# A change to a kernel

A Trainium2 kernel in Tile for eight cores. Each change is traced through the code before it is run; then its result is given, and at the end why.

## The inputs

From the reference program:

~~~python
D_MODEL = 2048
BATCH = 1
SEQ = 256
DEPTH = 2
N_DIFF_HEADS = 4
DIFF_HEAD_DIM = 128
DIFF_V_DIM = 2 * DIFF_HEAD_DIM
N_DIFF_MAPS = 2 * N_DIFF_HEADS
Q_BLOCK = 128
N_RET_HEADS = 4
RET_KEY_DIM = 256
RET_V_DIM = 256
RET_CHUNK = 128
ROPE_BASE = 10000.0
NUM_BUCKETS = 32
MAX_DISTANCE = 128
POOL_WINDOWS = (2, 4, 8, 16)
N_POOL_GROUPS = 4
POOL_GROUP_DIM = D_MODEL // N_POOL_GROUPS
D_FF = 5632
CONV_WIDTH = 3
EPS = 1e-6
NEG_INF = -1e30
DIFF_QK_WIDTH = N_DIFF_HEADS * 2 * DIFF_HEAD_DIM
DIFF_V_WIDTH = N_DIFF_HEADS * DIFF_V_DIM
RET_QK_WIDTH = N_RET_HEADS * RET_KEY_DIM
RET_V_WIDTH = N_RET_HEADS * RET_V_DIM
IN_SPLITS = (DIFF_QK_WIDTH, DIFF_QK_WIDTH, DIFF_V_WIDTH,
             RET_QK_WIDTH, RET_QK_WIDTH, RET_V_WIDTH, RET_V_WIDTH)
IN_WIDTH = sum(IN_SPLITS)
MIX_WIDTH = DIFF_V_WIDTH + RET_V_WIDTH
N_PAR_LAYERS = (DEPTH + 1) // 2
N_POOL_LAYERS = DEPTH // 2
kernel_name = "hybrid_diffattn_retention_pool_convffn"
_drawn_inputs = setup_float32
def setup_float32(seed: int = 0) -> dict:
    key = jax.random.key(0)
    ks = jax.random.split(key, 20)
    f32 = jnp.float32
    nrm = lambda k, shape, s: jax.random.normal(k, shape, f32) * s
    return {
        "x": nrm(ks[0], (BATCH, SEQ, D_MODEL), 1.0),
        "rel_bias": nrm(ks[1], (NUM_BUCKETS, N_DIFF_MAPS), 0.5),
        "mix_norm": 1.0 + nrm(ks[2], (DEPTH, D_MODEL), 0.02),
        "ffn_norm": 1.0 + nrm(ks[3], (DEPTH, D_MODEL), 0.02),
        "final_norm": 1.0 + nrm(ks[4], (D_MODEL,), 0.02),
        "w_in": nrm(ks[5], (N_PAR_LAYERS, D_MODEL, IN_WIDTH), D_MODEL ** -0.5),
        "w_out": nrm(ks[6], (N_PAR_LAYERS, MIX_WIDTH, D_MODEL), MIX_WIDTH ** -0.5),
        "lam_q1": nrm(ks[7], (N_PAR_LAYERS, DIFF_HEAD_DIM), 0.1),
        "lam_k1": nrm(ks[8], (N_PAR_LAYERS, DIFF_HEAD_DIM), 0.1),
        "lam_q2": nrm(ks[9], (N_PAR_LAYERS, DIFF_HEAD_DIM), 0.1),
        "lam_k2": nrm(ks[10], (N_PAR_LAYERS, DIFF_HEAD_DIM), 0.1),
        "diff_subln": 1.0 + nrm(ks[11], (N_PAR_LAYERS, DIFF_V_DIM), 0.02),
        "pool_w": nrm(ks[12], (N_POOL_LAYERS, N_POOL_GROUPS, POOL_GROUP_DIM, POOL_GROUP_DIM), POOL_GROUP_DIM ** -0.5),
        "pool_scale": 1.0 + nrm(ks[13], (N_POOL_LAYERS, D_MODEL), 0.02),
        "w_up": nrm(ks[14], (DEPTH, D_MODEL, 2 * D_FF), D_MODEL ** -0.5),
        "conv_w": nrm(ks[15], (DEPTH, CONV_WIDTH, 2 * D_FF), CONV_WIDTH ** -0.5),
        "conv_b": nrm(ks[16], (DEPTH, 2 * D_FF), 0.01),
        "w_down": nrm(ks[17], (DEPTH, D_FF, D_MODEL), D_FF ** -0.5),
    }
def setup_float32(seed=0):
    import zlib
    import numpy as np
    out = dict(_drawn_inputs(seed))
    spreads = {}
    factors = {'ffn_norm': 3.319,
     'final_norm': 2.865,
     'lam_k1': 3.146,
     'lam_q2': 3.07,
     'diff_subln': 5.341,
     'pool_scale': 4.934,
     'conv_b': 6.905}
    for name, (base, spread) in spreads.items():
        noise = np.random.default_rng([zlib.crc32(name.encode()), seed]).standard_normal(out[name].shape)
        drawn = base * np.exp(spread * noise) if base else spread * noise
        out[name] = __import__('jax').numpy.asarray(drawn.astype(out[name].dtype))
    for name, factor in factors.items():
        out[name] = (out[name] * factor).astype(out[name].dtype)
    return out
def setup_inputs():
    return {k: jnp.asarray(v).astype(jnp.bfloat16) for k, v in setup_float32(0).items()}
~~~

## The kernel

This version passes the check below. Parts that the changes do not touch are left out, as marked.

~~~python
import math
import ml_dtypes
import numpy as np
import concourse.bass as bass
import concourse.tile as tile
from concourse import mybir
C8 = ("core_a", "core_b", "hbm")
GROUPS = [list(range(8))]
BF = mybir.dt.bfloat16
F32 = mybir.dt.float32
ALU = mybir.AluOpType
ACT = mybir.ActivationFunctionType
AX = mybir.AxisListType
ET = mybir.EngineType
D = 2048
KB = 16
FPC = 704
DFF = 5632
EPS = 1e-6
# ... lines 20 to 36 left out
def _consts():
    tok = np.arange(128)
    ident = np.eye(128)
    flip = np.eye(128)[::-1]
    sel = (tok[:, None] % 16 == np.arange(16)[None, :]).astype(np.float64)
# ... lines 42 to 44 left out
    pb = np.zeros((128, 4, 3, 128))
    for g, w in enumerate(WINDOWS):
        for half in range(2):
            t = np.arange(128) + 128 * half
            cnt = np.minimum(t + 1.0, float(w))
            src = np.arange(128)[:, None] + 128 * half
# ... lines 51 to 77 left out
def kernel(tc: tile.TileContext, ins: dict, outs: list) -> None:
    nc = tc.nc
    pid = nc.partition_id()
    C = {k: nc.inline_tensor(v, name="cst_" + k) for k, v in _consts().items()}
# ... lines 82 to 90 left out
def _emit(tc, nc, pid, C, ins, outs, wp, cp, ap, ps, dp):
    V, A, G, PE, SP = nc.vector, nc.scalar, nc.gpsimd, nc.tensor, nc.sync
    early = tc.sbuf_pool(name="ep", bufs=1)
    ep = early.__enter__()
    turn = [0]
    def acc(name, shape=(128, 512), dt=F32):
        turn[0] += 1
        return ps.tile(list(shape), dt, name=name, tag=f"acc{turn[0] % 4}", bufs=1)
    def ups(name):
        return ps.tile([128, 2, 256], F32, name=name, tag="u", bufs=2)
    def tps(name, shape=(128, 512), dt=F32):
        return ps.tile(list(shape), dt, name=name, tag="t", bufs=2)
    xb = [[ap.tile([128, D], BF, name=f"x{t}_{i}") for i in range(2)] for t in range(2)]
    x1, x2, xf = ([xb[t][i % 2] for t in range(2)] for i in range(3))
    x0 = [ep.tile([128, D], BF, name=f"x0_{t}") for t in range(2)]
    rbuf = [ap.tile([128, D], BF, name=f"rbuf{t}") for t in range(2)]
    h1r = [ap.tile([128, 256], BF, name=f"h1r{t}") for t in range(2)]
    yr = [ap.tile([128, 512], BF, name=f"yr{t}") for t in range(2)]
    own = [ap.tile([128, D], BF, name=f"own{t}") for t in range(2)]
    shared = rbuf + h1r + yr + x1 + x2
    ctx = tc.collective(replica_groups=GROUPS, shared_outs=[b[:] for b in shared], sems=20)
    cx = ctx.__enter__()
    sem = list(cx.sems)
    def exch(buf, src, **pat):
        s = sem.pop(0)
        inc = cx.remote_dma_broadcast_einops(buf, src, remote_sem=s, **pat)
        cx.wait_inc(s, inc, acquire=[buf])
    def send_part(buf, part, c0=0, c1=D):
        exch(buf[:, c0:c1], part[:, c0:c1], rearrange="R (S p) f -> S (R p) f")
    def send_rows(buf, rows):
        exch(buf, rows, repeat="R p f -> S (R p) f")
    wis = [wp.tile([128, 4 * 1408], BF, name=f"wi{q}", tag="wa", bufs=8) for q in range(4)]
    tails = [w[:, 5120:5632] for w in wis]
# ... lines 124 to 132 stand in the diff
        held = 0
        for prev, n in reversed(loads):
            if held >= ahead:
                tc.add_manual_dep(d.ins, prev.ins.name,
                                  mybir.DependencyInfo(mybir.DependencyClass.Sync, mybir.DependencyReason.DATA),
                                  reason="limits the loads queued ahead of an exchange")
                break
            held += n
        loads.append((d, size))
        return d
    def load_x(t):
        for c in range(2):
# ... lines 145 to 161 stand in the diff
    A.dma_start(out=rb[:], in_=ins["rel_bias"][:, :])
    f2 = [ep.tile([128, 2, 256], F32, name=f"f2{t}") for t in range(2)]
    mk = f2[1][0:2].rearrange("p a b -> p (a b)")[:, 0:384]
    A.dma_start(out=mk, in_=C["mask"][:, :])
    cw = scr[0][0:8, 0:1408]
    for src, r0, r1 in ((ins["conv_w"][:, :, :].rearrange("l t f -> (l t) f"), 0, 6), (ins["conv_b"][:, :], 6, 8)):
        G.dma_start(out=cw[r0:r1, 0:704], in_=src[:, bass.ds(pid * FPC, 704)])
        G.dma_start(out=cw[r0:r1, 704:768], in_=src[:, bass.ds(pid * FPC + DFF + 640, 64)])
        G.dma_start(out=cw[r0:r1, 768:1408], in_=src[:, bass.ds(pid * FPC + DFF, 640)])
    for t in range(2):
        G.memset(own[t][:], 0.0)
    wd0 = [wp.tile([128, 2, D], BF, name=f"wd0_{q}") for q in range(3)]
    G.memset(wd0[2][64:128, 1, :], 0.0)
    def load_rope(t):
        SP.dma_start(out=rope[:, :, t * 128:(t + 1) * 128], in_=C["rope"][:, :].rearrange("p (s t) -> p s t", s=2)[:, :, t * 128:(t + 1) * 128])
        SP.dma_start(out=dec[:, t, :], in_=C["dec"][:, bass.ds(pid * 256 + t * 128, 128)])
    wi, wo = [], []
    for q in range(4):
        w = wis[q]
        v = w[:, 0:4096].rearrange("p (k s c) -> p k s c", k=4, s=4)
        for k in range(4):
            src = ins["w_in"][0, (4 * q + k) * 128:(4 * q + k + 1) * 128, :].rearrange("p (s c) -> p s c", c=1024)
            src = src[:, bass.ds((pid // 4) * 3, 4), bass.ds((pid % 4) * 256, 256)]
            wdma = SP.dma_start(out=v[:, k], in_=src)
            if 4 * q + k == 13:
                rope = ep.tile([128, 2, 256], F32, name="rope")
                dec = ep.tile([128, 2, 128], F32, name="dec")
                load_rope(0)
        wi.append(v)
        wo.append(w[:, 4096:5120].rearrange("p (k c) -> p k c", k=2))
        if q == 0:
            load_x(1)
    ones = cp.tile([128, 128], F32, name="ones")
    V.memset(ones[:], 1.0)
# ... lines 196 to 202 stand in the diff
            V.tensor_tensor(out=out, in0=in_, in1=g.unsqueeze(2).to_broadcast([128, g.shape[1], n]), op=ALU.mult)
        else:
            for k in range(g.shape[1]):
                A.activation(out[:, k, :], in_[:, k, :], ACT.Copy, scale=g[:, k:k + 1])
    def rstd_col(name, parts, eps, p=128):
        s = cp.tile([128, 1], F32, name=name + "_s")
        r = cp.tile([128, 1], F32, name=name + "_r")
        b = parts[1] if len(parts) == 2 else 0.0
        V.tensor_scalar(out=s[0:p], in0=parts[0], scalar1=b, scalar2=eps, op0=ALU.add, op1=ALU.add)
        G.tensor_tensor(out=r[0:p], in0=s[0:p], in1=mhalf[0:p, :], op=ALU.pow)
        return r
    RB = {}
    def row_rstd(l, t, x):
# ... lines 216 to 224 stand in the diff
        return r, dg
    def row_bcast(l, t, dg):
        if l not in RB:
            RB[l] = ap.tile([128, 256], F32, name=f"RB{l}", tag="RB", bufs=2)
        p = tps(f"rbp{l}{t}", (128, 128))
        PE.matmul(p[:, :], ones[:], dg[:], start=True, stop=True)
        A.activation(RB[l][:, t * 128:(t + 1) * 128], p[:], ACT.Copy)
    hT = {}
    def transpose_in(l, t, x, g, q, eng, pool):
        if l not in hT:
            hT[l] = [ap.tile([128, 4, 256], BF, name=f"hT{l}_{i}", tag=f"hT{i}", bufs=2) for i in range(4)]
        tp = pool(f"tr{l}{t}{q}")
        for k in range(4):
            kb = 4 * q + k
            PE.transpose(tp[:, k, :], x[:, kb * 128:(kb + 1) * 128], ident)
        mul_g(eng, hT[l][q][:, :, t * 128:(t + 1) * 128], tp[:], g[:, 4 * q:4 * q + 4], 128)
    def tp_t(name):
        return tps(name, (128, 4, 128), BF)
    def tp_u(name):
# ... lines 244 to 255 stand in the diff
    PB = [acc(f"PB{i}") for i in range(2)]
    pqk, pgv = {}, {}
    for t, P in enumerate((PA, PB)):
        pqk[t] = P[0][:].rearrange("p (s m c) -> p s m c", s=2, m=2)
        pgv[t] = P[1][:]
    def proj(t, kb):
        w = wi[kb // 4][:, kb % 4]
        h = hT[-1][kb // 4][:, kb % 4, t * 128:(t + 1) * 128]
        st, sp = kb == 0, kb == 15
        for s in range(2):
            for m in range(2):
                PE.matmul(pqk[t][:, s, m, :], w[:, s, m * 128:(m + 1) * 128], h, start=st and s == 0 and m == 0, stop=sp, skip_group_check=True)
        for m in range(2):
            PE.matmul(pgv[t][:, m * 128:(m + 1) * 128], w[:, 3, m * 128:(m + 1) * 128], h, start=st and m == 0, stop=sp, skip_group_check=True)
        PE.matmul(pgv[t][:, 256:512], h, w[:, 2, :], start=False, stop=sp, skip_group_check=True)
    bd = [None]
    def bias_row():
        bps = ps.tile([2, 384], F32, name="bps", tag="t", bufs=2)
        PE.matmul(bps[:, :], rb[:, :], oh, start=True, stop=True)
        bv = scr[1][0:2, 512:896]
# ... lines 276 to 288 stand in the diff
                PE.transpose(cps[:, b, :], cw[:, b * 128:(b + 1) * 128], ident[0:8, 0:8])
# ... lines 290 to 304 stand in the diff
        SP.dma_start(out=TB[:, m, :], in_=bass.AP(bda.tensor, bda.offset + m * 384, [[1, 128], [1, 256]]))
    lamv = tails[1].rearrange("p (a b) -> p a b", a=4)
    for n, nm in enumerate(("lam_q1", "lam_k1", "lam_q2", "lam_k2")):
        SP.dma_start(out=lamv[:, n, :], in_=ins[nm][0:1, :].to_broadcast([128, 128]))
    load_rope(1)
# ... lines 310 to 324 stand in the diff
                v = wd0[q][:]
            else:
                w = wp.tile([128, 4 * 1408], BF, name=f"wd{l}_{q}", tag="wa", bufs=8)
                v = w[:, 0:2 * D].rearrange("p (k c) -> p k c", k=2)
            if q == 2 and l == 1:
                G.memset(v[64:128, 1, :], 0.0)
# ... lines 331 to 347 stand in the diff
        ls = cp.tile([128, 2], F32, name="ls")
        for n in range(2):
            V.scalar_tensor_tensor(out=lj[:], in0=lamv[:, 2 * n, :], scalar=1.0, in1=lamv[:, 2 * n + 1, :], op0=ALU.mult, op1=ALU.mult, accum_out=ls[:, n:n + 1])
        le = cp.tile([128, 2], F32, name="le")
        A.activation(le[:], ls[:], ACT.Exp)
        V.tensor_scalar(out=nlam[:], in0=le[:, 1:2], scalar1=le[:, 0:1], scalar2=LAM_INIT, op0=ALU.subtract, op1=ALU.subtract)
    RBx = RB[-1]
    ro = [cp.tile([128, 1], F32, name=f"ro{t}") for t in range(2)]
    mT = [ep.tile([128, 2, 128], BF, name=f"mT{t}") for t in range(2)]
    kq = [[ep.tile([128, 2, 128], BF, name=f"{n}{t}") for t in range(2)] for n in "kq"]
    vv = [ep.tile([128, 256], BF, name=f"vv{t}") for t in range(2)]
    am = [ep.tile([128, 256], BF, name=f"am{t}") for t in range(2)]
    at = [ep.tile([128, 2, 128], BF, name=f"at{t}") for t in range(2)]
    oj = ap.tile([128, 1024], BF, name="oj", tag="ja", bufs=1)[:, 0:256]
    cl = [cp.tile([128, 8], F32, name=f"cl{t}") for t in range(2)]
    def sl(t):
# ... lines 364 to 370 stand in the diff
        mp = tps(f"{nm}mp{t}", (128, 2, 128))
        op_ = tps(f"{nm}op{t}", (128, 256))
        n = t + 1
        for m in range(2):
            for j in range(n):
                PE.matmul(mp[:, m, :], vv[j][:, m * 128:(m + 1) * 128], at[t][:, j, :], start=j == 0, stop=j == n - 1)
        for j in range(n):
# ... lines 378 to 383 stand in the diff
        A.activation(vv[t][:], pgv[t][:, 256:512], ACT.Copy, scale=rx[t][:])
        if t == 0:
            pb_(0, 2)
        n = 128 * (t + 1)
        sp_ = ups(f"sp{t}")
        for m in range(2):
            PE.matmul(sp_[:, m, 0:n], flip, TB[:, m, 256 - n:256], start=True, stop=False, skip_group_check=True)
            for j in range(t + 1):
                PE.matmul(sp_[:, m, sl(j)], kq[1][t][:, m, :], kq[0][j][:, m, :], start=False, stop=True, skip_group_check=True)
        V.tensor_reduce(out=cl[t][:, 0:2], in_=sp_[:, :, 0:n], axis=AX.X, op=ALU.max, negate=True)
        for m in (1, 0):
            A.activation(f2[t][:, m, 0:n], sp_[:, m, 0:n], ACT.Exp, bias=cl[t][:, m:m + 1], accum_out=cl[t][:, 4 + m:5 + m])
        if t == 0:
            pb_(2, 5)
    def d_rest(t):
        if t == 0:
            lambda_col()
        n = 128 * (t + 1)
        c = cl[t]
        V.reciprocal(c[:, 3:4], c[:, 5:6])
        V.scalar_tensor_tensor(out=c[:, 3:4], in0=c[:, 4:5], scalar=c[:, 3:4], in1=nlam[:], op0=ALU.mult, op1=ALU.mult)
        V.scalar_tensor_tensor(out=am[t][:, 0:n], in0=f2[t][:, 1, 0:n], scalar=c[:, 3:4], in1=f2[t][:, 0, 0:n], op0=ALU.mult, op1=ALU.add)
        V.tensor_scalar(out=c[:, 6:7], in0=c[:, 4:5], scalar1=c[:, 4:5], scalar2=EPS / (1.0 - LAM_INIT) ** 2, op0=ALU.mult, op1=ALU.mult)
        atp = tps(f"atp{t}", (128, 2, 128), BF)
        for j in range(t + 1):
            PE.transpose(atp[:, j, :], am[t][:, sl(j)], ident)
        if t == 0:
            pb_(5, 6)
        V.tensor_copy(at[t][:, 0:t + 1, :], atp[:, 0:t + 1, :])
        mp = attend(t, "d", 1.0 / (16.0 * (1.0 - LAM_INIT)))
        if t == 0:
# ... lines 415 to 421 stand in the diff
        mc, ms = f2[t][:, :, 0:128], f2[t][:, :, 128:256]
        A.activation(vv[t][:], pgv[t][:, 256:512], ACT.Copy, scale=rx[t][:])
        for s, dst in ((1, kq[0][t]), (0, kq[1][t])):
            V.tensor_tensor(out=mc, in0=pqk[t][:, s], in1=cr[:, 0:1, :].to_broadcast([128, 2, 128]), op=ALU.mult)
            V.tensor_tensor(out=ms, in0=pqk[t][:, s], in1=cr[:, 1:2, :].to_broadcast([128, 2, 128]), op=ALU.mult)
            G.tensor_tensor(out=dst[:, 0, :], in0=mc[:, 0, :], in1=ms[:, 1, :], op=ALU.subtract)
            V.tensor_tensor(out=dst[:, 1, :], in0=mc[:, 1, :], in1=ms[:, 0, :], op=ALU.add)
        V.tensor_tensor(out=mc, in0=pgv[t][:, 0:256].rearrange("p (m c) -> p m c", m=2), in1=rb_(t), op=ALU.mult)
        A.activation(ms, mc, ACT.Silu)
        if t == 0:
            pb_(0, 4)
        sp_ = ups(f"rsp{t}")
        for s in range(t + 1):
            for m in range(2):
                PE.matmul(sp_[:, s, 0:128], kq[0][t - s][:, m, :], kq[1][t][:, m, :], start=m == 0, stop=m == 1)
        V.tensor_tensor(out=at[t][:, 0:t + 1, :], in0=sp_[:, 0:t + 1, 0:128], in1=dec[:, 0:t + 1, :], op=ALU.mult)
        if t == 1:
            pass
    def r_rest(t):
        if t == 0:
            pb_(4, 5)
        mp = tps(f"rmp{t}", (128, 2, 128))
        op_ = tps(f"rop{t}", (128, 256))
        n = t + 1
        for m in range(2):
            for s in range(n):
                PE.matmul(mp[:, m, :], vv[t - s][:, m * 128:(m + 1) * 128], at[t][:, s, :], start=s == 0, stop=s == n - 1)
        for s in range(n):
            PE.matmul(op_[:, :], at[t][:, s, :], vv[t - s][:], start=s == 0, stop=s == n - 1)
        A.activation(oj, op_[:, :], ACT.Square, scale=1.0 / 16.0, accum_out=cl[t][:, 2:3])
        if t == 0:
# ... lines 453 to 459 stand in the diff
        part = part_tile(f"po{t}")
        for n in range(4):
            p = acc(f"o{t}{n}")
            for k in range(2):
                PE.matmul(p[:], mT[t][:, k, :], wo[n][:, k, :], start=k == 0, stop=k == 1)
            V.scalar_tensor_tensor(out=part[:, n * 512:(n + 1) * 512], in0=p[:], scalar=ro[t][:], in1=x0[t][:, n * 512:(n + 1) * 512],
                                   op0=ALU.mult, op1=ALU.add)
        send_part(rbuf[t], part)
    def evac_part(dst, n, psum, res):
        V.scalar_tensor_tensor(out=dst[:, n * 512:(n + 1) * 512], in0=res[:, n * 512:(n + 1) * 512], scalar=0.125,
                               in1=psum[:], op0=ALU.mult, op1=ALU.add)
    def sum_rows(name, buf):
        tiles = []
        for n in range(4):
            p = acc(f"{name}_sum{n}", (16, 512))
            PE.matmul(p[:, :], sel, buf[:, n * 512:(n + 1) * 512], start=True, stop=True)
            tiles.append(p)
        return tiles
    def evac_rows(dst, tiles):
        for n in range(4):
            if n % 2 == 0:
                A.activation(dst[0:16, n * 512:(n + 1) * 512], tiles[n][:, :], ACT.Copy)
            else:
                V.tensor_copy(dst[0:16, n * 512:(n + 1) * 512], tiles[n][:, :])
    turn[0] = 4
    with tc.If(pid < 4) as cmp:
        d_scores(0)
        d_rest(0)
# ... lines 488 to 493 stand in the diff
        p = ps.tile([128, 512], F32, name=f"o0{n}", tag=f"acc{1 + n % 2}", bufs=1)
        for k in range(2):
            PE.matmul(p[:], mT[0][:, k, :], wo[n][:, k, :], start=k == 0, stop=k == 1)
        V.scalar_tensor_tensor(out=part[:, n * 512:(n + 1) * 512], in0=p[:], scalar=ro[0][:], in1=x0[0][:, n * 512:(n + 1) * 512],
# ... lines 498 to 515 stand in the diff
    lp = late.__enter__()
# ... lines 517 to 528 stand in the diff
        u = ups(f"u{l}{t}{j}")
        for s, b in enumerate([j, 6 + j] if j < 5 else [5]):
            for kb in range(16):
                PE.matmul(u[:, s, 0:n], wu[l][kb // 4][:, kb % 4, b * 128:(b + 1) * 128],
                          hT[l][kb // 4][:, kb % 4, lo:lo + n], start=kb == 0, stop=kb == 15)
        return u
    def up_a(l, t, j, u):
        lo, n = (0, 128) if t == 0 else (126, 130)
        blocks = [j, 6 + j] if j < 5 else [5]
        nb = len(blocks)
        us = lp.tile([128, 2, 130], F32, name=f"us{l}{t}{j}", tag="us", bufs=2)
        V.tensor_tensor(out=us[:, 0:nb, 0:n], in0=u[:, 0:nb, 0:n], in1=RB[l][:, lo:lo + n].unsqueeze(1).to_broadcast([128, nb, n]), op=ALU.mult)
        h = n - 128
# ... lines 542 to 547 left out
    def up_b(l, t, j, us, ys):
        h = 0 if t == 0 else 2
        blocks = [j, 6 + j] if j < 5 else [5]
        for d in (1, 2):
            for s, b in enumerate(blocks):
# ... lines 553 to 555 left out
                src = us[:, s, h + a - d:h + 128 - d]
                if d == 2 and s == 0 and len(blocks) == 2:
                    z = lp.tile([128, 128], F32, name=f"z{l}{t}{j}", tag="z", bufs=2)
                    A.activation(z[:, a:128], src, ACT.Copy, scale=tap)
                    G.tensor_tensor(out=y[:, a:128], in0=y[:, a:128], in1=z[:, a:128], op=ALU.add)
                else:
                    V.scalar_tensor_tensor(out=y[:, a:128], in0=src, scalar=tap, in1=y[:, a:128], op0=ALU.mult, op1=ALU.add)
        act = actb[t]
        if j < 5:
            A.activation(ys[1][:], ys[1][:], ACT.Silu)
            G.tensor_tensor(out=act[:, j, :], in0=ys[1][:], in1=ys[0][:], op=ALU.mult)
        else:
            sgt = lp.tile([128, 128], F32, name=f"sg{l}{t}{j}", tag="z", bufs=2)
# ... lines 569 to 599 stand in the diff
            j = lp.tile([16, 512], BF, name=f"{name}j{n}", tag=f"pj{n == 3}", bufs=1)
            if n == 3:
                o = own[t][0:16, n * 512:(n + 1) * 512]
                V.tensor_copy(o, tiles[n][:, :])
                V.scalar_tensor_tensor(out=j[:], in0=o, scalar=1.0 / D, in1=o, op0=ALU.mult, op1=ALU.mult, accum_out=s4[:, n:n + 1])
            else:
                A.activation(j[:], tiles[n][:, :], ACT.Square, scale=D ** -0.5, accum_out=s4[:, n:n + 1])
        s1 = cp.tile([16, 1], F32, name=f"{name}1")
# ... lines 608 to 617 stand in the diff
        for n in range(4):
            if n % 2 == 0:
                V.tensor_scalar(out=h1[:, n * 512:(n + 1) * 512], in0=tiles[n][:, :], scalar1=r[0:16], scalar2=None, op0=ALU.mult)
            else:
                A.activation(h1[:, n * 512:(n + 1) * 512], tiles[n][:, :], ACT.Copy, scale=r[0:16])
        exch(h1r[t][:], h1[:], rearrange="R p (S f) -> S (R p) f")
    def pool_own(t):
        for n in range(3):
            A.activation(own[t][0:16, n * 512:(n + 1) * 512], head[t][0][n][:, :], ACT.Copy)
    pT = {}
    def pool_mid(t):
        pp = tps(f"plp{t}", (128, 2, 128))
        for j in range(2):
            if t == 1:
                PE.matmul(pp[:, j, :], h1r[0][:, j * 128:(j + 1) * 128], pb[:, 2, :], start=True, stop=False)
            PE.matmul(pp[:, j, :], h1r[t][:, j * 128:(j + 1) * 128], pb[:, t, :], start=t == 0, stop=True)
        pT[t] = lp.tile([128, 2, 128], BF, name=f"pT{t}")
        mul_g(V, pT[t][:], pp[:], g_mix1, 128)
    def pool_proj(t):
# ... lines 637 to 643 stand in the diff
        tiles = []
        for g in range(4):
            p = ps.tile([16, 512], F32, name=f"x2p{t}{g}", tag="ut"[g // 2], bufs=2)
            PE.matmul(p[:, :], i16, own[t][:, g * 512:(g + 1) * 512], start=True, stop=False)
            tiles.append(p)
        for g in range(4):
            PE.matmul(tiles[g][:, :], selg[g], yr[t][:], start=False, stop=True)
# ... lines 651 to 683 stand in the diff
~~~

## The check

Each version is built for the chip and then run in the instruction-level simulator with its race detector on. The run must end, and the outputs must be finite and agree with the reference within bounds. A version can fail by a data race, a semaphore race, a deadlock, NaN or inf, wrong values, a read of memory that it has not written, or a refusal by the build. The simulator fills memory that was never written with NaN and refuses most reads of bytes that still belong to an earlier tile. Tile gives a tile its slot at its first write; tiles of one tag take their slots in the order in which the code first writes them, while other ready work may be reordered; a deadlock over slots is found when the kernel is built.

## Change 1, to the kernel above

~~~diff
--- before.py
+++ after.py
@@ -124,9 +124,13 @@
     wz = tails[0]
     V.memset(wz, 0.0)
     scr = [ap.tile([128, D], BF, name=f"scr{i}", tag="part", bufs=2) for i in range(2)]
-    loads = []
+    loads, hold = [], []
     def wload(out, in_, ahead=800000):
         d = SP.dma_start(out=out, in_=in_)
+        if hold:
+            tc.add_manual_dep(d.ins, hold.pop().ins.name,
+                              mybir.DependencyInfo(mybir.DependencyClass.Sync, mybir.DependencyReason.DATA),
+                              reason="behind an exchange")
         size = 2
         for n in out.shape:
             size *= n
@@ -145,17 +149,18 @@
             SP.dma_start(out=x0[t][:, c * 1024:(c + 1) * 1024],
                          in_=ins["x"][0, t * 128:(t + 1) * 128, c * 1024:(c + 1) * 1024])
     cb = cp.tile([128, 352], BF, name="cb")
+    gn0 = ep.tile([16, 128], BF, name="gn0")
+    gn = ep.tile([64, 128], BF, name="gn")
+    V.memset(gn[:], 0.0)
+    A.dma_start(out=gn0[:], in_=ins["mix_norm"][0, :].rearrange("(k d) -> k d", d=128))
     A.dma_start(out=cb[:], in_=C["cb"][:, :])
     ident, flip, sel = cb[:, 0:128], cb[:, 128:256], cb[:, 256:272]
     selg = [cb[:, 272 + 16 * g:288 + 16 * g] for g in range(4)]
     i16 = cb[:, 336:352]
     load_x(0)
-    gn = ep.tile([64, 128], BF, name="gn")
-    V.memset(gn[:], 0.0)
-    A.dma_start(out=gn[0:16, :], in_=ins["mix_norm"][0, :].rearrange("(k d) -> k d", d=128))
-    A.dma_start(out=gn[16:48, :], in_=ins["ffn_norm"][:, :].rearrange("l (k d) -> (l k) d", d=128))
-    A.dma_start(out=gn[48:50, :], in_=ins["mix_norm"][1, bass.ds(pid * 256, 256)].rearrange("(k d) -> k d", d=128))
-    A.dma_start(out=gn[50:52, :], in_=ins["diff_subln"][0, :].rearrange("(k d) -> k d", d=128))
+    A.dma_start(out=gn[0:32, :], in_=ins["ffn_norm"][:, :].rearrange("l (k d) -> (l k) d", d=128))
+    A.dma_start(out=gn[32:34, :], in_=ins["mix_norm"][1, bass.ds(pid * 256, 256)].rearrange("(k d) -> k d", d=128))
+    A.dma_start(out=gn[34:36, :], in_=ins["diff_subln"][0, :].rearrange("(k d) -> k d", d=128))
     oh = scr[1][0:32, 0:384]
     A.dma_start(out=oh, in_=C["oh"][:, :])
     rb = ep.tile([32, 2], BF, name="rb")
@@ -196,7 +201,7 @@
     mhalf = cp.tile([128, 1], F32, name="mhalf")
     V.memset(mhalf[:], -0.5)
     warm = ups("warm")
-    for i in range(8):
+    for i in range(10):
         PE.matmul(warm[:].rearrange("p a b -> p (a b)"), wz[:, 0:128], wz, start=True, stop=True)
     def mul_g(eng, out, in_, g, n):
         if eng is V:
@@ -216,9 +221,13 @@
         name = f"rs{l}{t}"
         s2 = cp.tile([128, 2], F32, name=name + "_ss")
         ja = ap.tile([128, 1024], BF, name=name + "_ja", tag="ja", bufs=1)
-        jv = ap.tile([128, 1024], BF, name=name + "_jv", tag="jv", bufs=1)
-        A.activation(ja[:], x[:, 0:1024], ACT.Square, scale=D ** -0.5, accum_out=s2[:, 0:1])
-        V.scalar_tensor_tensor(out=jv[:], in0=x[:, 1024:2048], scalar=1.0 / D, in1=x[:, 1024:2048], op0=ALU.mult, op1=ALU.mult, accum_out=s2[:, 1:2])
+        if l < 0:
+            jv = ap.tile([128, 1024], BF, name=name + "_jv", tag="jv", bufs=1)
+            V.scalar_tensor_tensor(out=jv[:], in0=x[:, 1024:2048], scalar=1.0 / D, in1=x[:, 1024:2048], op0=ALU.mult, op1=ALU.mult, accum_out=s2[:, 1:2])
+            A.activation(ja[:], x[:, 0:1024], ACT.Square, scale=D ** -0.5, accum_out=s2[:, 0:1])
+        else:
+            for i in range(2):
+                A.activation(ja[:], x[:, i * 1024:(i + 1) * 1024], ACT.Square, scale=D ** -0.5, accum_out=s2[:, i:i + 1])
         r = rstd_col(name, [s2[:, 0:1], s2[:, 1:2]], EPS)
         dg = ap.tile([128, 128], F32, name=name + "_dg", tag="dg", bufs=2)
         V.tensor_scalar(out=dg[:], in0=ident, scalar1=r[:], scalar2=None, op0=ALU.mult)
@@ -244,12 +253,14 @@
         return ps.tile([128, 4, 128], BF, name=name, tag="u", bufs=2)
     def tp_a(name):
         return acc(name, (128, 4, 128), BF)
-    gps = tps("gps", (128, 64), BF)
-    PE.transpose(gps[:, :], gn[:, :], ident[0:64, 0:64])
+    gps = tps("gps", (128, 16), BF)
+    PE.transpose(gps[:, :], gn0[:, :], ident[0:16, 0:16])
+    g_mix0 = cp.tile([128, 16], F32, name="gmix0")
+    V.tensor_copy(g_mix0[:], gps[:, :])
+    g_mix0 = g_mix0[:]
     gcol = cp.tile([128, 64], F32, name="gcol")
-    V.tensor_copy(gcol[:], gps[:, :])
-    g_mix0, g_ffn = gcol[:, 0:16], [gcol[:, 16:32], gcol[:, 32:48]]
-    g_mix1, g_sub = gcol[:, 48:50], gcol[:, 50:52]
+    g_ffn = [gcol[:, 0:16], gcol[:, 16:32]]
+    g_mix1, g_sub = gcol[:, 32:34], gcol[:, 34:36]
     for q in range(4):
         transpose_in(-1, 0, x0[0], g_mix0, q, V if q < 3 else A, tp_t if q < 2 else tp_u)
     PA = [acc(f"PA{i}") for i in range(2)]
@@ -276,13 +287,18 @@
         V.tensor_tensor(out=bv, in0=bps[:, :], in1=mk, op=ALU.add)
         bd[0] = dp.tile([2, 384], BF, name="bd")
         A.dma_start(out=bd[0][:], in_=bv)
+    rx = [None, None]
+    dgx = [None, None]
     for kb in range(16):
         proj(0, kb)
         if kb == 1:
             bias_row()
         if kb == 2:
-            rx = [None, None]
-            rx[0], dg0 = row_rstd(-1, 0, x0[0])
+            rx[0], dgx[0] = row_rstd(-1, 0, x0[0])
+        if kb == 3:
+            g2 = tps("gps2", (128, 64), BF)
+            PE.transpose(g2[:, :], gn[:, :], ident[0:64, 0:64])
+            V.tensor_copy(gcol[:], g2[:, :])
         if kb == 4:
             cps = ps.tile([128, 11, 8], BF, name="cps", tag="u", bufs=2)
             for b in range(11):
@@ -290,15 +306,18 @@
             cc = cp.tile([128, 11, 8], F32, name="cc")
             A.activation(cc[:], cps[:], ACT.Copy)
         if kb == 5:
-            row_bcast(-1, 0, dg0)
-        if kb in (6, 8, 10, 12):
-            q = (kb - 6) // 2
-            transpose_in(-1, 1, x0[1], g_mix0, q, V if q % 2 == 0 else A, tp_t)
+            row_bcast(-1, 0, dgx[0])
+            V.tensor_scalar(out=x0[0][:], in0=x0[0][:], scalar1=0.125, scalar2=None, op0=ALU.mult)
+        if 6 <= kb <= 9:
+            transpose_in(-1, 1, x0[1], g_mix0, kb - 6, V if kb % 2 == 0 else A, tp_t)
+        if kb == 10:
+            rx[1], dgx[1] = row_rstd(-1, 1, x0[1])
         if kb == 12:
-            rx[1], dg1 = row_rstd(-1, 1, x0[1])
-    row_bcast(-1, 1, dg1)
-    for t in range(2):
-        V.tensor_scalar(out=x0[t][:], in0=x0[t][:], scalar1=0.125, scalar2=None, op0=ALU.mult)
+            V.tensor_scalar(out=x0[1][:], in0=x0[1][:], scalar1=0.125, scalar2=None, op0=ALU.mult)
+        if kb == 13:
+            row_bcast(-1, 1, dgx[1])
+        if 12 <= kb:
+            proj(1, kb - 12)
     TB = tails[2].rearrange("p (a b) -> p a b", a=2)
     bda = bd[0][:]
     for m in range(2):
@@ -310,15 +329,16 @@
     for n in range(4):
         wload(wo[n], ins["w_out"][0, :, n * 512:(n + 1) * 512].rearrange("(k p) c -> p k c", p=128))
     wu, wd = [], []
-    def load_up(l):
+    def up_tiles(l):
         tiles = [wp.tile([128, 4 * 1408], BF, name=f"wu{l}_{q}", tag="wa", bufs=8) for q in range(4)]
         tiles = [w[:].rearrange("p (k c) -> p k c", k=4) for w in tiles]
-        for dst, n, off in ((0, 384, 0), (768, 384, DFF), (384, 320, 384), (704, 64, DFF + 640), (1152, 256, DFF + 384)):
-            for q in range(4):
-                src = ins["w_up"][l, q * 512:(q + 1) * 512, :].rearrange("(k p) c -> p k c", p=128)
-                wload(tiles[q][:, :, dst:dst + n], src[:, :, bass.ds(pid * FPC + off, n)])
         wu.append(tiles)
-    def load_down(l):
+    def load_up(l, a=0, b=20, ahead=800000):
+        pieces = [(q, p) for p in ((0, 384, 0), (768, 384, DFF), (384, 320, 384), (704, 64, DFF + 640), (1152, 256, DFF + 384)) for q in range(4)]
+        for q, (dst, n, off) in pieces[a:b]:
+            src = ins["w_up"][l, q * 512:(q + 1) * 512, :].rearrange("(k p) c -> p k c", p=128)
+            wload(wu[l][q][:, :, dst:dst + n], src[:, :, bass.ds(pid * FPC + off, n)], ahead)
+    def load_down(l, ahead=800000):
         tiles = []
         for q in range(3):
             if l == 0:
@@ -331,17 +351,11 @@
             for k in range(2):
                 kk = 2 * q + k
                 n = 128 if kk < 5 else 64
-                wload(v[0:n, k, :], ins["w_down"][l, kk * 128:kk * 128 + n, :])
+                wload(v[0:n, k, :], ins["w_down"][l, kk * 128:kk * 128 + n, :], ahead)
             tiles.append(v)
         wd.append(tiles)
-    load_up(0)
-    load_down(0)
-    pw = wp.tile([128, 2, 512], BF, name="pw")
-    wload(pw[:], ins["pool_w"][0, 0, :, :].rearrange("(k p) c -> p k c", p=128))
-    pb = cp.tile([128, 3, 128], BF, name="pb")
-    wload(pb[:], C["pb"][:, bass.ds((pid // 2) * 384, 384)].rearrange("p (s t) -> p s t", s=3))
-    psc = cp.tile([128, 512], BF, name="psc")
-    wload(psc[:], ins["pool_scale"][0:1, :].to_broadcast([128, 512]))
+    up_tiles(0)
+    load_up(0, 0, 6)
     nlam = cp.tile([128, 1], F32, name="nlam")
     def lambda_col():
         lj = ep.tile([128, 128], F32, name="lj")
@@ -364,7 +378,7 @@
         return slice(t * 128, (t + 1) * 128)
     def pb_(a, b):
         for kb in range(a, b):
-            proj(1, kb)
+            proj(1, kb + 4)
     def rb_(t):
         return RBx[:, sl(t)].unsqueeze(1).to_broadcast([128, 2, 128])
     def attend(t, nm, square_scale):
@@ -378,6 +392,8 @@
             PE.matmul(op_[:, :], at[t][:, j, :], vv[j][:], start=j == 0, stop=j == n - 1)
         A.activation(oj, op_[:, :], ACT.Square, scale=square_scale, accum_out=cl[t][:, 2:3])
         return mp
+    def rstd_pow(t):
+        G.tensor_tensor(out=ro[t][:], in0=cl[t][:, 7:8], in1=mhalf[:], op=ALU.pow)
     def d_scores(t):
         V.tensor_tensor(out=kq[0][t][:], in0=pqk[t][:, 1], in1=rb_(t), op=ALU.mult)
         V.scalar_tensor_tensor(out=kq[1][t][:], in0=pqk[t][:, 0], scalar=128.0 ** -0.5, in1=rb_(t), op0=ALU.mult, op1=ALU.mult)
@@ -415,7 +431,6 @@
             pb_(6, 7)
         mul_g(V, mT[t][:], mp[:], g_sub, 128)
         V.tensor_scalar(out=c[:, 7:8], in0=c[:, 2:3], scalar1=c[:, 6:7], scalar2=None, op0=ALU.add)
-        G.tensor_tensor(out=ro[t][:], in0=c[:, 7:8], in1=mhalf[:], op=ALU.pow)
     def r_scores(t):
         cr = rope[:, :, sl(t)]
         V.tensor_tensor(out=cr, in0=cr, in1=rb_(t), op=ALU.mult)
@@ -453,7 +468,6 @@
             pb_(5, 7)
         V.tensor_tensor(out=mT[t][:], in0=mp[:], in1=f2[t][:, :, 128:256], op=ALU.mult)
         V.tensor_scalar(out=cl[t][:, 7:8], in0=cl[t][:, 2:3], scalar1=EPS, scalar2=None, op0=ALU.add)
-        G.tensor_tensor(out=ro[t][:], in0=cl[t][:, 7:8], in1=mhalf[:], op=ALU.pow)
     def part_tile(name):
         return ap.tile([128, D], BF, name=name, tag="part", bufs=2)
     def out_proj(t):
@@ -488,6 +502,7 @@
     with cmp.Else():
         r_scores(0)
         r_rest(0)
+    rstd_pow(0)
     turn[0] = 4
     part = part_tile("po0")
     for n in range(4):
@@ -498,18 +513,30 @@
                                op0=ALU.mult, op1=ALU.add)
         pb_(7 + n, 8 + n)
     send_part(rbuf[0], part)
-    pb_(11, 16)
+    hold.append(cx.last_trigger)
+    load_up(0, 6, 12)
+    pb_(11, 12)
+    def sum_own0():
+        evac_rows(own[0], sum_rows("e10", rbuf[0]))
     with tc.If(pid < 4) as cmp:
         d_scores(1)
+        sum_own0()
+        d_rest(1)
     with cmp.Else():
         r_scores(1)
-    tiles = sum_rows("e10", rbuf[0])
-    evac_rows(own[0], tiles)
+        sum_own0()
+        r_rest(1)
     send_rows(x1[0][:], own[0][0:16, :])
-    with tc.If(pid < 4) as cmp:
-        d_rest(1)
-    with cmp.Else():
-        r_rest(1)
+    hold.append(cx.last_trigger)
+    load_up(0, 12, 20)
+    load_down(0)
+    pw = wp.tile([128, 2, 512], BF, name="pw")
+    wload(pw[:], ins["pool_w"][0, 0, :, :].rearrange("(k p) c -> p k c", p=128))
+    pb = cp.tile([128, 3, 128], BF, name="pb")
+    wload(pb[:], C["pb"][:, bass.ds((pid // 2) * 384, 384)].rearrange("p (s t) -> p s t", s=3))
+    psc = cp.tile([128, 512], BF, name="psc")
+    wload(psc[:], ins["pool_scale"][0:1, :].to_broadcast([128, 512]))
+    rstd_pow(1)
     out_proj(1)
     early.__exit__(None, None, None)
     late = tc.sbuf_pool(name="lp", bufs=1, reuse_waits="tile")
@@ -517,12 +544,13 @@
     actb = [lp.tile([128, 6, 128], BF, name=f"act{i}") for i in range(2)]
     for i in range(2):
         G.memset(actb[i][64:128, 5, :], 0.0)
-    load_up(1)
+    up_tiles(1)
+    load_up(1, ahead=390000)
     fng = lp.tile([16, D], BF, name="fng")
     SP.dma_start(out=fng[:], in_=ins["final_norm"][:].rearrange("(a d) -> a d", a=1).to_broadcast([16, D]))
     def norm_T(l, t, x):
         for q in range(4):
-            transpose_in(l, t, x, g_ffn[l], q, V if q < 3 else A, tp_t if q < 2 else tp_a)
+            transpose_in(l, t, x, g_ffn[l], q, V, tp_t if q < 2 else tp_a)
         return row_rstd(l, t, x)[1]
     def up_mm(l, t, j):
         lo, n = (0, 128) if t == 0 else (126, 130)
@@ -569,31 +597,40 @@
             A.activation(sgt[0:64, :], ys[0][64:128, :], ACT.Silu)
             G.tensor_tensor(out=act[0:64, 5, :], in0=sgt[0:64, :], in1=ys[0][0:64, :], op=ALU.mult)
     def up_half(l, t, dg, between):
-        us = [up_mm(l, t, 0), up_mm(l, t, 1)]
+        us = []
+        def mm(j):
+            us.append(up_mm(l, t, j))
+            for f in between.get((j, 0), ()):
+                f()
+        mm(0)
+        mm(1)
         row_bcast(l, t, dg)
         pend = None
         for j in range(6):
             if j >= 2:
-                us.append(up_mm(l, t, j))
+                mm(j)
             new = up_a(l, t, j, us[j])
             if pend:
                 up_b(l, t, j - 1, *pend)
             pend = new
-            for f in between.get(j, ()):
+            for f in between.get((j, 1), ()):
                 f()
         up_b(l, t, 5, *pend)
-    def down(l, t, res, buf, mid=None):
+    def down(l, t, res, buf, mid=None, pieces=1):
         part = part_tile(f"pd{l}{t}")
         p = [acc(f"dn{l}{t}{n}") for n in range(4)]
-        for ks in (range(0, 4), range(4, 6)):
+        for ks in (range(0, 2), range(2, 4), range(4, 6)):
             for n in range(4):
                 for k in ks:
                     PE.matmul(p[n][:], actb[t][:, k, :], wd[l][k // 2][:, k % 2, n * 512:(n + 1) * 512], start=k == 0, stop=k == 5)
                 if k == 5:
                     evac_part(part, n, p[n], res)
-            if k == 3 and mid:
+                    if (n + 1) * pieces % 4 == 0:
+                        w = D // pieces
+                        i = (n + 1) * pieces // 4 - 1
+                        send_part(buf, part, i * w, (i + 1) * w)
+            if k == 1 and mid:
                 mid()
-        send_part(buf, part)
     def sum_rstd(name, tiles, t):
         s4 = cp.tile([16, 4], F32, name=f"{name}4")
         for n in (3, 0, 1, 2):
@@ -608,10 +645,10 @@
         V.tensor_reduce(out=s1[:], in_=s4[:], axis=AX.X, op=ALU.add)
         return rstd_col(f"{name}r", [s1[:]], EPS, p=16)
     head = {}
-    def pool_head(t):
-        tiles = sum_rows(f"e2{t}", rbuf[t])
-        r = sum_rstd(f"ph{t}", tiles, t)
-        head[t] = tiles, r
+    def pool_sum(t):
+        head[t] = sum_rows(f"e2{t}", rbuf[t])
+    def pool_stats(t):
+        head[t] = head[t], sum_rstd(f"ph{t}", head[t], t)
     def pool_send(t):
         tiles, r = head[t]
         h1 = lp.tile([16, D], BF, name=f"h1{t}", tag="h1", bufs=1)
@@ -637,7 +674,7 @@
         yp = tps(f"yp{t}")
         for j in range(2):
             PE.matmul(yp[:], pT[t][:, j, :], pw[:, j, :], start=j == 0, stop=j == 1)
-        y = lp.tile([128, 512], BF, name=f"ypool{t}")
+        y = lp.tile([128, 512], BF, name=f"ypool{t}", tag="yp", bufs=1)
         V.tensor_tensor(out=y[:], in0=yp[:], in1=psc[:], op=ALU.mult)
         exch(yr[t][:], y[:], rearrange="R (S p) f -> S (R p) f")
     def pool_tail(t):
@@ -651,33 +688,54 @@
         x2o = lp.tile([16, D], BF, name=f"x2o{t}", tag="h1", bufs=1)
         evac_rows(x2o, tiles)
         send_rows(x2[t][:], x2o[:])
-    def final_rows(t):
-        tiles = sum_rows(f"e3{t}", rbuf[t])
-        r = sum_rstd(f"fr{t}", tiles, t)
-        f = lp.tile([16, D], BF, name=f"fin{t}", tag="h1", bufs=1)
+    fin = {}
+    def final_sum(t):
+        fin[t] = sum_rows(f"e3{t}", rbuf[t])
+    def final_scale(t):
+        tiles = fin[t]
+        s4 = cp.tile([16, 4], F32, name=f"fs4{t}")
+        q = lp.tile([16, D], BF, name=f"fq{t}", tag="h1", bufs=1)
         for n in range(4):
-            V.scalar_tensor_tensor(out=f[:, n * 512:(n + 1) * 512], in0=tiles[n][:, :], scalar=r[0:16], in1=fng[:, n * 512:(n + 1) * 512], op0=ALU.mult, op1=ALU.mult)
-        send_rows(xf[t][:], f[:])
-        SP.dma_start(out=outs[0][0, t * 128:(t + 1) * 128, :], in_=xf[t][:])
+            j = lp.tile([16, 512], BF, name=f"fj{t}{n}", tag="pj0", bufs=1)
+            A.activation(j[:], tiles[n][:, :], ACT.Square, scale=D ** -0.5, accum_out=s4[:, n:n + 1])
+            V.tensor_tensor(out=q[:, n * 512:(n + 1) * 512], in0=tiles[n][:, :], in1=fng[:, n * 512:(n + 1) * 512], op=ALU.mult)
+        s1 = cp.tile([16, 1], F32, name=f"fs1{t}")
+        V.tensor_reduce(out=s1[:], in_=s4[:], axis=AX.X, op=ALU.add)
+        fin[t] = q, rstd_col(f"fr{t}", [s1[:]], EPS, p=16)
+    def final_send(t):
+        q, r = fin[t]
+        for c, eng in ((0, SP), (1, A)):
+            h = slice(c * 1024, (c + 1) * 1024)
+            if c == 0:
+                V.tensor_scalar(out=q[:, h], in0=q[:, h], scalar1=r[0:16], scalar2=None, op0=ALU.mult)
+            else:
+                A.activation(q[:, h], q[:, h], ACT.Copy, scale=r[0:16])
+            send_rows(xf[t][:, h], q[:, h])
+        for c, eng in ((0, SP), (1, A)):
+            h = slice(c * 1024, (c + 1) * 1024)
+            (SP if t == 0 else eng).dma_start(out=outs[0][0, t * 128:(t + 1) * 128, h], in_=xf[t][:, h])
     def sum_own1():
         tiles = sum_rows("e11", rbuf[1])
         evac_rows(own[1], tiles)
         send_rows(x1[1][:], own[1][0:16, :])
     def pool_steps(t):
-        return {1: [lambda: pool_head(t)], 2: [lambda: pool_send(t), lambda: pool_own(t)], 4: [lambda: pool_mid(t)], 5: [lambda: pool_proj(t)]}
+        return {(0, 0): [lambda: pool_sum(t)], (0, 1): [lambda: pool_stats(t)], (1, 1): [lambda: pool_send(t)], (2, 1): [lambda: pool_own(t)],
+                (3, 1): [lambda: pool_mid(t)], (4, 1): [lambda: pool_proj(t)]}
     dg = norm_T(0, 0, x1[0])
-    up_half(0, 0, dg, {1: [sum_own1]})
+    up_half(0, 0, dg, {(1, 1): [sum_own1]})
     down(0, 0, x1[0], rbuf[0])
     dg = norm_T(0, 1, x1[1])
     up_half(0, 1, dg, pool_steps(0))
-    load_down(1)
+    load_down(1, ahead=390000)
     down(0, 1, x1[1], rbuf[1], mid=lambda: pool_tail(0))
     dg = norm_T(1, 0, x2[0])
     up_half(1, 0, dg, pool_steps(1))
     down(1, 0, x2[0], rbuf[0], mid=lambda: pool_tail(1))
     dg = norm_T(1, 1, x2[1])
-    up_half(1, 1, dg, {2: [lambda: final_rows(0)]})
-    down(1, 1, x2[1], rbuf[1])
-    final_rows(1)
+    up_half(1, 1, dg, {(1, 0): [lambda: final_sum(0)], (2, 1): [lambda: final_scale(0)], (3, 1): [lambda: final_send(0)]})
+    down(1, 1, x2[1], rbuf[1], pieces=2)
+    final_sum(1)
+    final_scale(1)
+    final_send(1)
     ctx.__exit__(None, None, None)
     late.__exit__(None, None, None)
~~~

### Trace

1. Hunks in order.
- `hold` list: the next `wload` gets a Sync edge on a held instruction.
- `gn` is split into `gn0` [16,128] and `gn` [64,128], with ffn at rows 0:32, mix1 at 32:34 and subln at 34:36.
- Warm matmuls go from 8 to 10.
- `row_rstd` uses tag "ja" twice for l>=0.
- `gps` becomes 16 columns; `g2` (tag "t") fills `gcol` at kb 3.
- `proj(1, 0..3)` moves into the first loop, and `pb_` shifts by 4.
- `up_tiles`/`load_up` are split; the `pw`, `pb`, `psc` loads move.
- `rstd_pow` moves out of the branches.
- `sum_own0` moves into both branches of one If, together with `d_rest(1)`/`r_rest(1)`.
- `load_up(1)` and `load_down(1)` get a smaller `ahead`.
- `norm_T` multiplies only on V.
- `up_half` keys become pairs; `down` gains `pieces` and three k ranges.
- `pool_head` is split; `ypool` is tagged "yp" with one slot.
- The final rows are split into sum, scale and send, in column halves.

2. Does every exchange still find a semaphore? `sems=20` and `sem.pop(0)` takes one per exchange. Parts: po0, po1, pd00, pd01, pd10, and pd11 in two pieces make 7. Rows: x1 twice, x2 twice, and xf two halves for two t, make 8. h1r is 2 and yr is 2. The total is 19, so one remains.

3. Gains. `gn0` is written whole by DMA before `PE.transpose(gps[:, :], gn0[:, :], ident[0:16, 0:16])`. `gn` is memset whole, then rows 0:36 are loaded, so the 64-row transpose reads no unwritten byte. Columns: ffn l=0 at 0:16, l=1 at 16:32, mix1 at 32:34, subln at 34:36, which match the new slices. `gcol` is filled at kb 3, and its readers (`g_sub` in `d_rest`, then `g_ffn`, `g_mix1`) come later in code. `g_mix0` is written before its first `transpose_in`. These operands are sound.

4. Does the second projection cover 16 blocks once each? The loop gives `proj(1, kb - 12)` for kb 12..15, that is 0, 1, 2, 3. In the first If, `pb_` covers a=0..6, giving 4..10 in either branch (d: 0-2, 2-5, 5-6, 6-7; r: 0-4, 4-5, 5-7). `pb_(7+n, 8+n)` for n=0..3 gives 11..14, and `pb_(11, 12)` gives 15, with `sp` true there. Start is set only at kb 0. Its hT input for t=1 is finished at kb 9, before kb 12. The count is exact.

5. Scaling of x0. `x0[0]` is multiplied by 0.125 at kb 5, after its transposes (before the loop) and its `row_rstd` (kb 2). `x0[1]` is multiplied at kb 12, after transposes at 6..9 and statistics at kb 10. Tile's access history orders these write-after-read pairs. Residuals read the scaled values later, as intended.

6. PSUM tags around the merged If. `acc` increments `turn` before naming: PA takes turns 1, 2, so acc1 and acc2; PB takes 3, 4, so acc3 and acc0. Each has `bufs=1`. `pqk[1]` is PB[0] in acc3 and `pgv[1]` is PB[1] in acc0. Then `turn[0] = 4`, and the o0 tiles name acc1 and acc2 explicitly without advancing it.

7. In the If branch, `sum_own0` calls `sum_rows("e10", rbuf[0])`: turns 5, 6, 7, 8 give acc1, acc2, acc3, acc0. In Else the same function runs again: turns 9..12, the same four tags. The first two trips need o00..o03 released, and their last reads stand before the If. Trip 3 (acc3) and trip 4 (acc0) need PB[0] and PB[1] released.

8. Are PB's accesses over at that point? On the If path, `d_scores(1)` has read `pqk[1]` and `pgv[1][:, 256:512]`, and `d_rest` reads neither. As runtime values the data are dead. However, the Else branch holds further accessors of those same tiles: `r_scores(1)` reads `pgv[t][:, 256:512]`, `pqk[t][:, s]` and `pgv[t][:, 0:256]` for t=1. Tile's release of a tile depends on all of its accessors, and there is one trace holding both branches. The release of PB[0] and PB[1] therefore stands behind instructions of Else.

9. Can Else's reads be scheduled ahead of the If's third sum? An If body is scheduled as a discrete unit and its contents cannot be interleaved with outside instructions; `cmp.Else()` directly follows. So e10_sum2 in the If wants acc3, acc3 waits for PB[0]'s release, that release waits for `r_scores(1)` in Else, and Else waits for the If body to end. That is a cycle over a one-slot tag.

10. Does the version before contain such a crossing? There `tiles = sum_rows("e10", rbuf[0])` stood after the Else, where both branches' reads of PB had ended. In the first If, the o0 tiles take no acc tag inside a branch: they follow Else. The "t" and "u" tiles taken in a branch are created and last read in that branch, so they release within it. The crossing is thus new to this change. The printed lines do not show branch-aware release, so some doubt stays.

11. `cx.last_trigger` is held after `send_part` and after `send_rows`; each hold is popped by the next `wload` (`load_up(0, 6, 12)`, `load_up(0, 12, 20)`). The trigger is earlier in code, so the edge points backward. Its attribute is not defined in printed lines.

12. Weights. `load_up(0, 0, 6)`, `(6, 12)` and `(12, 20)` cover 20 pieces of five shapes by four q. Tag "wa" holds 4 wi plus 4 wu0; wu1 replaces wi after `out_proj(1)`; the three wd1 tiles replace wu0 after `up_half(0, 1)`. The order holds.

13. Later phases. `pool_sum` takes four acc tiles after `norm_T`'s two `tp_a`; they are read by `pool_stats`, `pool_send` and `pool_own` before `down` takes four. Tag "h1" runs h10, x2o0, h11, x2o1, fq0, fq1, each sent before the next one's writing must finish. `final_scale` reads at most one PSUM tensor per V instruction. `final_send` sends only `q` halves already scaled. `down` with pieces=2 sends at n=1 (columns 0:1024) and n=3 (1024:2048), each after its evacuations. `send_rows` targets x1's buffers, last read in `down(0, t)`.

14. Weighing. Steps 2 to 5 and 11 to 13 show no arithmetic or liveness error. The crossing of step 9 would be met first, while the build allocates slots. It rests on release following every accessor of both branches. The forecast is a slot deadlock between the If's `e10` sums and PB, found when the kernel is built; should release follow each branch on its own, the rest would likely run correctly.

Verdict before the run: it deadlocks (chance of passing: 36 in 100).

### Result

The version deadlocked.

~~~text
concourse.bass_interp.DeadlockException: Deadlock detected!
Tile e10_sum2_748 (needed by I-749, InstMatmult from kernel.py::489) is waiting for a slot of tag 'acc3' of pool 'ps' (bufs=1); all of that tag's slots are held by PB0_248.
If the tiles on a line above must be live at the same time, raise bufs= for their tag or give some of them another tag.
Core 0, ins I-751, InstMatmult from kernel.py::489 deadlocked waiting for instruction I-749, InstMatmult from kernel.py::489 to start in instruction I-751
Core 0, ins I-754, InstActivation from kernel.py::495 deadlocked waiting for instruction I-749, InstMatmult from kernel.py::489 to complete in instruction I-754
Core 0, ins I-755, InstTensorCopy from kernel.py::497 deadlocked waiting for instruction I-751, InstMatmult from kernel.py::489 to complete in instruction I-755
Core 0, ins I-756, InstReciprocal from kernel.py::419 deadlocked waiting for instruction I-755, InstTensorCopy from kernel.py::497 to start in instruction I-756
Core 0, ins I-757, InstTensorScalarPtr from kernel.py::420 deadlocked waiting for instruction I-756, InstReciprocal from kernel.py::419 to complete in instruction I-757
Core 0, ins I-758, InstTensorScalarPtr from kernel.py::421 deadlocked waiting for instruction I-757, InstTensorScalarPtr from kernel.py::420 to complete in instruction I-758
Core 0, ins I-759, InstTensorScalarPtr from kernel.py::422 deadlocked waiting for instruction I-758, InstTensorScalarPtr from kernel.py::421 to start in instruction I-759
Core 0, ins I-761, InstMatmult from kernel.py::425 deadlocked waiting for instruction I-758, InstTensorScalarPtr from kernel.py::421 to complete in instruction I-761
Core 0, ins I-761, InstMatmult from kernel.py::425 deadlocked waiting for instruction I-751, InstMatmult from kernel.py::489 to start in instruction I-761
Core 0, ins I-762, InstMatmult from kernel.py::425 deadlocked waiting for ins
~~~

## Trying a fix

Step 9 found it: e10_sum2_748, needed by I-749, waits for acc3, whose one slot PB0_248 holds. PB[1] in acc0 would stop e10_sum3 likewise. A repair can keep both arms' sums off these two tags; acc1 and acc2, last used by o02 and o03, are free.

~~~diff
--- before.py
+++ after.py
@@ -518,5 +518,12 @@
     pb_(11, 12)
     def sum_own0():
-        evac_rows(own[0], sum_rows("e10", rbuf[0]))
+        for n in range(4):
+            cols = slice(n * 512, (n + 1) * 512)
+            p = ps.tile([16, 512], F32, name=f"e10_sum{n}", tag=f"acc{1 + n % 2}", bufs=1)
+            PE.matmul(p[:, :], sel, rbuf[0][:, cols], start=True, stop=True)
+            if n % 2 == 0:
+                A.activation(own[0][0:16, cols], p[:, :], ACT.Copy)
+            else:
+                V.tensor_copy(own[0][0:16, cols], p[:, :])
     with tc.If(pid < 4) as cmp:
         d_scores(1)
~~~

The four sums now alternate over acc1 and acc2, each copied out before its tag is taken again, and all are released within their arm. PB keeps acc3 and acc0 until the Else arm has read it. The counter turn stays at 4, so out_proj(1) still starts on acc1. The risk left is a later fault that the deadlock hid, such as an ordering in the split final rows; the printed code shows none. Chance of passing: 80 in 100.

The patched version passed the check.

The run confirms that taking acc1 and acc2 alternately opens the cycle: the version builds and passes the whole check, though it was not run on a chip. This cures the fault for the check. Both arms keep their sums between scores and rest. Given up is having four sums in flight: the third waits for the first's copy, the fourth for the second's. By the same rule, moving `sum_own0()` after Else should also open the cycle, but it loses its place in the arms; that variant was not run.

## Why change 1 failed

The deciding rule is the builder's: it orders both arms, the If arm as a closed unit before Else, and a tile's release follows all its accessors, those in Else included. That a core runs only one arm does not help. The message shows the held slot; that the later readers stand in `r_scores(1)` comes from the printed code.

Before the change `tiles = sum_rows("e10", rbuf[0])` stood after Else, when both arms' reads of PB were past.

On a chip. The build stops while the instructions are being ordered, so no program exists and nothing reaches a chip.

The trace in hindsight. Steps 7 to 9 decided it.

Recounted and holding: 19 exchanges against `sems=20`; `proj(1, ...)` 0 to 3, 4 to 10, 11 to 14 and 15; 20 `load_up` pieces.

The result settles step 10's doubt about branch-aware release: the slot was still held while the If arm waited. Step 11 left `cx.last_trigger` unprinted; the patched version keeps those lines and passes, so that doubt closes too. Step 14's remark that the rest would likely run is borne out by the patched version, in which no second fault showed.

To carry over. When a change moves the first write of a tile into an If arm, list which tiles hold the slots of its tag and look for their accessors, reads or writes, in the Else arm: such a slot is not free until those have been ordered, which is after the If arm. If every slot of the tag is held by tiles that the Else arm still accesses, the build deadlocks.
